# A change to a kernel

A Trainium2 kernel in Tile. Each change is traced through the code before it is run; then its result is given, and at the end why.

## The inputs

From the reference program:

~~~python
D_MODEL = 1024
BATCH = 1
SEQ = 512
DEPTH = 1
NSA_HEADS = 8
NSA_KV_GROUPS = 2
NSA_HEADS_PER_GROUP = NSA_HEADS // NSA_KV_GROUPS
NSA_HEAD_DIM = 64
CMP_BLOCK = 32
CMP_STRIDE = 16
CMP_RATIO = CMP_BLOCK // CMP_STRIDE
CMP_HIDDEN = 256
SLC_BLOCK = 64
SLC_TOPK = 16
WINDOW = 512
Q_BLOCK = 128
GLA_HEADS = 4
GLA_KEY_DIM = 64
GLA_VAL_DIM = 128
GLA_RANK = 16
GLA_TAU = 16.0
GLA_CHUNK = 64
MOE_GROUPS = 4
MOE_EXPERTS_PER_GROUP = 8
MOE_N_EXPERTS = MOE_GROUPS * MOE_EXPERTS_PER_GROUP
MOE_TOPK = 2
MOE_D_FF = 512
ROPE_THETA = 10000.0
EPS = 1e-6
NEG_INF = -1e30
FORCED_SCORE = 1e4
NSA_Q_W = NSA_HEADS * NSA_HEAD_DIM
NSA_KV_W = NSA_KV_GROUPS * NSA_HEAD_DIM
GLA_QK_W = GLA_HEADS * GLA_KEY_DIM
GLA_V_W = GLA_HEADS * GLA_VAL_DIM
IN_SPLITS = (NSA_Q_W,) + (NSA_KV_W,) * 6 + (3 * NSA_HEADS, GLA_QK_W, GLA_QK_W, GLA_V_W, GLA_RANK, GLA_V_W, D_MODEL, D_MODEL)
IN_WIDTH = sum(IN_SPLITS)
kernel_name = "hybrid_nsa_gla_hmoe_block"
~~~

The reference program's inputs, by name, type and shape:

~~~text
x: float32 [1, 512, 1024]
positions: int32 [1, 512]
g_mix: float32 [1, 1024]
w_in: float32 [1, 1024, 4904]
cmp_pos_k: float32 [1, 32, 64]
cmp_w1_k: float32 [1, 2048, 256]
cmp_b1_k: float32 [1, 256]
cmp_w2_k: float32 [1, 256, 64]
cmp_b2_k: float32 [1, 64]
cmp_pos_v: float32 [1, 32, 64]
cmp_w1_v: float32 [1, 2048, 256]
cmp_b1_v: float32 [1, 256]
cmp_w2_v: float32 [1, 256, 64]
cmp_b2_v: float32 [1, 64]
gla_w_a2: float32 [1, 16, 256]
gla_b_a: float32 [1, 256]
gla_norm_g: float32 [1, 512]
w_proj_nsa: float32 [1, 512, 1024]
w_proj_gla: float32 [1, 512, 1024]
w_out: float32 [1, 1024, 1024]
g_ffn: float32 [1, 1024]
w_grp: float32 [1, 1024, 4]
b_grp: float32 [1, 4]
w_exp: float32 [1, 1024, 32]
b_exp: float32 [1, 32]
w_gate: float32 [1, 32, 1024, 512]
w_up: float32 [1, 32, 1024, 512]
w_down: float32 [1, 32, 512, 1024]
g_final: float32 [1024]
~~~

## The kernel

This version passes the check below. Parts that the changes do not touch are left out, as marked.

~~~python
import itertools
import math
from contextlib import ExitStack
import numpy as np
import concourse.bass as bass
import concourse.bacc as bacc
import concourse.tile as tile
from concourse import mybir
from concourse.bass_utils import run_bass_kernel_spmd
F32 = mybir.dt.float32
F32R = mybir.dt.float32r
I32 = mybir.dt.int32
# ... lines 13 to 15 left out
OP = mybir.AluOpType
AX = mybir.AxisListType
PSUM = bass.MemoryType.PSUM
P = 128
T = 512
NT = 4
D = 1024
KD = 8
NE = 32
FF = 512
CAP = 64
EPS = 1e-6
ROOT = D ** -0.5
# ... lines 29 to 39 left out
LEVELS = tuple(range(24, 193, 28))
NSA = (-1, -2, 10, -1, 5, -2, -3, -4, 3, -5, -6, 5, -3, 4, -4, 2, -5, 2, -6, 2, -7, -8, 14, -7, 1, -8, 1,
       -9, -10, 14, -9, 1, -10, 1, -11, -12, 7, -11, 2, -12)
def _w_in_columns():
    r = np.arange
    q = np.concatenate([r(h * 64, h * 64 + 64) for hh in range(4) for h in (hh, hh + 4)])
    chunks = [r(512, 768), r(1304, 1560), r(1560, 1816),
              np.concatenate([r(896, 1024), r(1152, 1280), r(1280, 1304), r(2328, 2344)]),
              r(1816, 2072), r(2072, 2328), r(2344, 2600), r(2600, 2856),
              q[:256], q[256:], np.concatenate([r(768, 896), r(1024, 1152)])]
    chunks += [r(3880 + 256 * i, 4136 + 256 * i) for i in range(4)]
    chunks += [r(2856 + 256 * i, 3112 + 256 * i) for i in range(4)]
# ... lines 52 to 58 stand in the diff
    "M": [("lt", 128), ("wr", 288), ("br", 36), ("i8", 8), ("gffT", 8), ("two", 36)],
}
PK, NPK = {}, {}
for _g, _l in _PACKS.items():
    _o = 0
    for _n, _w in _l:
# ... lines 65 to 67 left out
PK_KEEP = PK["invf"][1]
def _levels():
    return [64, 32, 16, 8, 4, 2, 1]
def build(tc, A, dbg=None):
    nc = tc.nc
    dbg = dbg or {}
    top = ExitStack()
    mm = nc.tensor.matmul
    def pool(name, side, stack=None, **kw):
        return (stack or top).enter_context(tc.tile_pool(name=name, bufs=kw.pop("bufs", 1), side=side,
# ... lines 78 to 83 left out
    nc.sync.dma_start(keep, A["pkE"][:, :PK_KEEP])
    packs = {}
    def cst(n):
        g, o, w = PK[n]
        if g == "E":
            return keep[:, o:o + w] if o < PK_KEEP else packs[g][:, o - PK_KEEP:o - PK_KEEP + w]
        return packs[g][:, o:o + w]
    def load_pack(g, p, tag=None):
        o = PK_KEEP if g == "E" else 0
        packs[g] = p.tile([P, NPK[g] - o], F32, name=tag or "pk" + g)
        nc.sync.dma_start(packs[g], A["pk" + g][:, o:])
# ... lines 95 to 100 left out
    ident = cst("ident")
    E = mybir.EngineType
    Ust = ExitStack()
    upool = pool("upool", "left", Ust)
    Gst = ExitStack()
    gb = pool("decay", "left", Gst)
    r1 = pool("r1", "right")
    wst = pool("wst", "right")
    PSst = ExitStack()
    psz = pool("psz", None, PSst, bufs=2, space=PSUM)
    PS1 = ExitStack()
    psS = pool("psS", None, PS1, bufs=2, space=PSUM)
    psT = pool("psT", None, PS1, bufs=1, space=PSUM)
    psO = pool("psO", None, PS1, bufs=1, space=PSUM)
    uhi = upool.tile([P, KD, T], F32R, name="uhi")
    ulo = upool.tile([P, KD, T], F32R, name="ulo")
    def split(hi, lo, src, lo_engine=nc.vector, gain=None):
        if gain is None:
            nc.scalar.activation(hi, src, AF.Copy)
            lo_engine.tensor_tensor(lo, src, hi.bitcast(F32), op=OP.subtract)
        else:
            nc.scalar.activation(hi, src, AF.Copy, scale=gain)
            nc.vector.scalar_tensor_tensor(lo, src, gain, hi.bitcast(F32), op0=OP.mult, op1=OP.subtract)
    raws = [0]
    def wload(src, K, n, pieces=2, into=None, raws_in=None, gain=None):
        if into:
            hi, lo = (into[0].tile([P, K * n], F32R, name=nm) for nm in into[1:])
        else:
            hi, lo = (wst.tile([P, K * n], F32R, name=nm, bufs=2) for nm in ("whi", "wlo"))
        s = K * n // pieces
        for i in range(pieces):
            c = slice(i * s, (i + 1) * s)
            if raws_in:
                raw = raws_in.tile([P, s], F32, name=f"raw{i}")
            else:
                raw = wst.tile([P, s], F32, name=f"raw{raws[0] % 3}")
# ... lines 137 to 141 left out
    woff = np.cumsum([0] + [1024 * len(c) for c in CHUNKS]).tolist()
    def zload(c, **kw):
        n = len(CHUNKS[c])
        return wload(A["w_in"][woff[c]:woff[c + 1]].rearrange("(p m) -> p m", p=P), KD, n, **kw)
# ... lines 146 to 148 left out
    def z_tok_steps(w, evac, n=256, per=2, into=None):
        hi, lo = w
        for t0 in range(0, NT, per):
            ps = into[t0] if into and t0 in into else psz.tile([P, per, n], F32, name="z")
            for i in range(per):
                ts = slice((t0 + i) * P, (t0 + i + 1) * P)
                for k in range(KD):
                    mm(ps[:, i], uhi[:, k, ts], hi[:, k], start=k == 0, stop=False)
                    mm(ps[:, i], uhi[:, k, ts], lo[:, k], start=False, stop=False)
                    mm(ps[:, i], ulo[:, k, ts], hi[:, k], start=False, stop=k == KD - 1)
                    yield
            evac(t0, ps)
    def z_T_steps(w, half, evac):
        hi, lo = w
        cs = slice(half * P, half * P + P)
        ps = psz.tile([P, T], F32, name="z")
        for k in range(KD):
            mm(ps, hi[:, k, cs], uhi[:, k], start=k == 0, stop=False)
            mm(ps, lo[:, k, cs], uhi[:, k], start=False, stop=False)
            mm(ps, hi[:, k, cs], ulo[:, k], start=False, stop=k == KD - 1)
# ... lines 169 to 173 left out
    R2st = ExitStack()
# ... lines 175 to 196 left out
    for k0, n in FIRST:
        ks = slice(k0, k0 + n)
# ... lines 199 to 219 left out
    for k in range(KD):
        for half in range(2):
            cs = slice(half * P, half * P + P)
# ... lines 223 to 225 left out
    with tc.high_priority(offset=HP):
# ... lines 227 to 246 left out
    tp = psT.tile([P, NT, P], F32, name="T")
    for tt in range(NT):
# ... lines 249 to 277 left out
    cs_ = ep.tile([P, 5, 32], F32, name="cs")
    nc.scalar.activation(sn, ang, AF.Sin)
    nc.scalar.activation(cs_, nn, AF.Sin)
    for tt in range(NT):
# ... lines 282 to 302 left out
    tp = psT.tile([P, NT, P], F32, name="T")
    for tt in range(NT):
# ... lines 305 to 310 left out
        ps = aps[:, hp]
# ... lines 312 to 333 left out
    for half in range(2):
        z_T(w_c1, half, evac_gq)
    X = []
    for kv, half, pe in ((0, 1, "posv"), (1, 0, "posk")):
# ... lines 338 to 352 left out
    with tc.high_priority(offset=HP):
# ... lines 354 to 362 left out
        tp = psT.tile([P, NT, P], F32, name="T")
# ... lines 364 to 371 left out
        vp = psT.tile([P, 64], F32, name="T")
# ... lines 373 to 394 left out
    for half in range(2):
# ... lines 396 to 404 left out
        def f(t0, ps):
            for i in range(2):
                nc.scalar.activation(gvv[:, t0 + i, c0:c0 + 256], ps[:, i], AF.Copy,
                                     scale=rstd[:, t0 + i:t0 + i + 1])
# ... lines 409 to 417 left out
    tp = psT.tile([P, NT, P], F32, name="T")
# ... lines 419 to 456 left out
        ps = psS.tile([P, 8, 2, 64], F32, name="S")
# ... lines 458 to 487 left out
            tp = psT.tile([P, NT, P], F32, name="T")
# ... lines 489 to 494 left out
        def f(t0, ps):
            for i in range(2):
                nc.scalar.activation(Gs[:, t0 + i, c0:c0 + 256], ps[:, i], AF.Copy)
        return f
    def silu_gr(t):
        ts = gp.tile([P, 512], F32, name="tr", bufs=1)
# ... lines 501 to 508 left out
        for half in range(2):
            yield from z_T_steps(w, half, evac)
    def projections():
        todo = [(c, lambda w, e=e: z_tok_steps(w, e)) for c, e in ((4, evac_gv(0)), (5, evac_gv(256)), (6, evac_gr(0)), (7, evac_gr(256)))]
# ... lines 513 to 563 left out
        def f(t, a):
            sp = rp["p"].tile([P, 2, 4, 64], F32R, name="sp", bufs=2)
            a4 = a.rearrange("p (h g) d -> p h g d", g=2)
            nc.scalar.activation(sp[:, :, 0::3], a4, AF.Copy)
            nc.vector.tensor_tensor(sp[:, :, 1:3], a4, sp[:, :, 0::3].bitcast(F32), op=OP.subtract)
            yield
            tp = psT.tile([P, NT, P], F32, name="T")
            s8 = sp.bitcast(F32).rearrange("p h s d -> p (h s d)")
            for j in range(4):
                nc.tensor.transpose(tp[:, j], s8[:, j * P:j * P + P], ident)
            nc.scalar.activation(dst()[:, :, t * P:(t + 1) * P], tp, AF.Copy)
        return f
    def finish_k(t, a):
        ts = slice(t * P, t * P + P)
# ... lines 578 to 582 left out
        tp = psT.tile([P, NT, P], F32, name="T")
# ... lines 584 to 586 left out
        tp = psT.tile([P, NT, P], F32, name="T")
# ... lines 588 to 597 left out
    def ahead_by(n, of=nsa):
# ... lines 599 to 634 left out
    def turned(c):
        tp = psT.tile([P, NT, P], F32, name="T")
        for h in range(4):
            nc.tensor.transpose(tp[:, h], gla[c, "o"][:, h], ident)
        o = oThi[:, :, c * P:c * P + P]
        nc.scalar.activation(o, tp, AF.Copy)
        nc.vector.tensor_tensor(oTlo[:, :, c * P:c * P + P], tp, o.bitcast(F32), op=OP.subtract)
# ... lines 642 to 686 left out
        nc.vector.scalar_tensor_tensor(d, d, 1.0, ps, op0=OP.add, op1=OP.mult)
# ... lines 688 to 694 left out
        nc.vector.scalar_tensor_tensor(d, d, 1.0, ps, op0=OP.add, op1=OP.mult)
# ... lines 696 to 730 left out
        tp = psT.tile([P, NT, P], F32, name="T")
# ... lines 732 to 745 left out
        for tt, br, hp, i, nh, grp in us:
# ... lines 747 to 771 left out
    def transposed(tt, i, nh, pr, grp):
# ... lines 773 to 775 left out
        tp = psT.tile([P, nh * kn, P], F32, name="T")
# ... lines 777 to 780 left out
        if i // nh % 2:
            nc.scalar.activation(dst, tp, AF.Copy)
# ... lines 783 to 791 left out
    def attended(tt):
# ... lines 793 to 796 left out
        nc.scalar.activation(v(oN["hi"]), po_of[tt], AF.Copy)
        nc.vector.tensor_tensor(v(oN["lo"]), po_of[tt], v(oN["hi"]).bitcast(F32), op=OP.subtract)
    ahead_by(16 - FILL0 - (sum(f for f in NSA if f > 0) - 64), gate3)
    fillers = [(lambda i=i: wload(A["w_pg"][i], 4, 512, pieces=4, gain=lambda k: cst("gng")[:, k:k + 1]), lambda w, i=i: proj_steps(w, oThi, oTlo, evac_yb, i))
# ... lines 801 to 803 left out
    def steps():
        yield from gate3
        for i, (_, run) in enumerate(fillers):
            if i + 1 < len(fillers):
                w.append(fillers[i + 1][0]())
            yield from run(w[i])
    todo, done = steps(), [0]
    def fill(upto):
        while done[0] < upto:
            next(todo, None)
            done[0] += 1
    units = []
    for tt in (3, 2, 1, 0):
# ... lines 817 to 821 left out
    first = [n for n, u in enumerate(units) if not n or units[n - 1][0] != u[0]]
# ... lines 823 to 840 left out
    for n, (tt, br, hp, i, nh, grp) in enumerate(units):
        with tc.high_priority(offset=HP):
# ... lines 843 to 845 left out
        with tc.high_priority(offset=HP):
            transposed(tt, i, nh, prs.pop(n), grp)
# ... lines 848 to 854 left out
        if i + nh == 4:
# ... lines 856 to 861 left out
            later.append(fin)
# ... lines 863 to 870 left out
    for i in range(2):
        for _ in proj_steps(wload(A["w_pn"][i], 4, 512), oN["hi"], oN["lo"], evac_ya, i):
# ... lines 873 to 880 left out
    h4 = hpool.tile([P, NT, D], F32, name="h")
    h = [h4[:, t] for t in range(NT)]
    nc.sync.dma_start(h4, A["x"].rearrange("(t p) d -> p t d", p=P))
    W8 = hpool.tile([P, NT, NE // 2, 8], F32R, name="W8")
    val = hpool.tile([P, NT, NE], F32, name="val")
    rstd2 = hpool.tile([P, NT], F32, name="rstd2")
    cint = hpool.tile([P, 1], I32, name="cint")
    wk = pool("work", "right")
    RAst = ExitStack()
    ringA = pool("ring", "right", RAst)
    tiles = [(hpool, f"b{i}", 1, 2) for i in (0, 1)]
    tiles += [(ringA, f"a{i}", 1, 2) for i in (3, 4, 5, 6, 7, 9, 10)] + [(wst, "wlo", 2, 2)] * 2
    EARLY = len(tiles)
    tiles += [(ringA, f"a{i}", 1, 2) for i in range(3)]
# ... lines 895 to 902 stand in the diff
            for k in ks:
                for e in (2 * p, 2 * p + 1):
                    v = A[n][e].rearrange("(p k) f -> p k f", p=P)
                    c = v.shape[1] // 2
                    yield v[:, c * k:c * k + c]
        for p in range(NE // 2):
            yield from rows_of("w_gate", p, range(p > 0, 2))
            yield from rows_of("w_up", p, range(2))
            if p < NE // 2 - 1:
                yield from rows_of("w_gate", p + 1, range(1))
                yield from rows_of("w_down", p, range(2))
        for c0, n in TAIL:
            for e in (NE - 2, NE - 1):
                yield A["w_down"][e].rearrange("(p k) f -> p k f", p=P)[:, :, c0:c0 + n]
    todo = list(pieces())
# ... lines 918 to 923 stand in the diff
        for _ in range(count):
# ... lines 925 to 932 stand in the diff
    def weights():
        taken[0] += 1
        free[0] += 1
        return ready.pop(taken[0] - 1)
    def refill():
        fetch(free[0])
        free[0] = 0
    tokc = wk.tile([P, NT], F32, name="tokc")
    nc.gpsimd.iota(tokc, pattern=[[P, NT]], base=-T, channel_multiplier=1, allow_small_or_imprecise_dtypes=True)
    tokr = wk.tile([P, T], F32, name="tokr")
    nc.gpsimd.iota(tokr, pattern=[[1, T]], base=-T, channel_multiplier=0, allow_small_or_imprecise_dtypes=True)
    for i, f in ((3, 1.0), (7, 0.0)):
        nc.gpsimd.tensor_scalar(W8[:, :, :, i], tokc[:, :, None].to_broadcast([P, NT, NE // 2]), f, 1.0, op0=OP.mult, op1=OP.mult)
    dpool = pool("dram", None, bufs=1, space=bass.MemoryType.DRAM)
    hs = dpool.tile([T, D], F32, name="hs")
    ssq2 = wk.tile([P, NT, 5], F32, name="ssq2")
# ... lines 949 to 953 left out
    vhi = wk.tile([P, 8, P], F32R, name="xb")
    wrs = vhi[:, 4:].rearrange("p a b -> p (a b)")[:, :432].rearrange("p (k n) -> p k n", k=6)
    vhi = vhi[:, :4].rearrange("p (j t) c -> p j t c", j=2)
    vlo = wk.tile([P, 2, 2, P], F32R, name="hdT")
    vT2 = None
    def w_out_done(q, t, ps):
        cq = slice(q * 256, q * 256 + 256)
        d = h[t][:, cq]
        with tc.high_priority(offset=HP):
# ... lines 963 to 966 left out
        with tc.high_priority(offset=HP):
            tp = psT.tile([P, 2, P], F32, name="T")
            for j in range(2):
                nc.tensor.transpose(tp[:, j], d[:, j * P:j * P + P], ident)
            if q < 3:
                hi, lo = (v[:, :, t // 2] for v in (vhi, vlo))
                nc.scalar.activation(hi, tp, AF.Copy)
                nc.vector.tensor_tensor(lo, tp, hi.bitcast(F32), op=OP.subtract)
            else:
                vT = vT2[:, t // 2]
                if t < 2:
                    nc.scalar.activation(vT, tp, AF.Copy)
# ... lines 979 to 987 left out
        for j in range(2):
# ... lines 989 to 994 left out
            else:
                mm(lgs[t], vT[:, j], wr8[:, k], start=False, stop=k == KD - 1, skip_group_check=True)
    loads = ExitStack()
    loads.enter_context(tc.manual_schedule(engines={E.SP}))
    raw_out = []
    for q in range(4):
        w3 = A["w_out"][q].rearrange("p (k n) -> p k n", k=KD)
        if q == 0:
            raw_out.append([wst.tile([P, 4, 256], F32, name=f"raw{i}") for i in (0, 2)])
            for kh in range(2):
                nc.sync.dma_start(raw_out[0][kh], w3[:, 4 * kh:4 * kh + 4])
        else:
            raw = ringA.tile([P, KD, 256], F32, name=f"a{q - 1}")
            nc.sync.dma_start(raw, w3)
            raw_out.append([raw[:, :4], raw[:, 4:]])
    load_pack("M", wst, tag="raw1")
    for i in range(EARLY):
        fetch()
    fetch(2)
    wr8 = cst("wr").rearrange("p (k n) -> p k n", k=KD)
    nc.vector.tensor_tensor(wr8, wr8, cst("gffT")[:, :, None].to_broadcast([P, KD, 36]), op=OP.mult)
    for k, o in enumerate((0, 36)):
        w = wrs[:, :, o:o + 36]
        if k == 0:
# ... lines 1019 to 1029 stand in the diff
    row = lambda i: sm[:, i]
    wide = lambda a, n: a[:, :, None].to_broadcast([P, NT, n])
    tt, red = nc.vector.tensor_tensor, nc.vector.tensor_reduce
    finishing = []
    def advance():
        for g in (finishing[::-1] if q == 3 and kh else list(finishing)):
            if next(g, g) is g:
                finishing.remove(g)
    for q in range(4):
        with tc.manual_schedule(engines={E.PE} if q < 3 else {E.PE, E.Pool}) if True else ExitStack():
            ps2 = [psz.tile([P, 2, 256], F32, name="z") for _ in range(2)]
            for kh in range(2):
                w = wst.tile([P, 2, 4, 256], F32R, name="whi", bufs=2)
# ... lines 1043 to 1045 left out
                for t in (0, 2, 1, 3):
                    ts = slice(t * P, t * P + P)
                    ps = ps2[t // 2][:, t % 2]
                    for k in range(4):
                        mhi, mlo = (m[:, k, ts] for m in Mt[kh])
                        mm(ps, mhi, w[:, 0, k], start=t % 2 == 0 and kh == 0 and k == 0, stop=False, skip_group_check=True)
                        mm(ps, mhi, w[:, 1, k], start=False, stop=False, skip_group_check=True)
# ... lines 1053 to 1059 stand in the diff
                        for tt_ in range(NT):
                            c = tt_ % 2 * 256 + tt_ // 2 * P
                            mm(lgs[tt_], lgTs[:, c:c + P], cst("two")[:72], start=tt_ in (0, 3), stop=False, skip_group_check=True)
                    if kh:
                        finishing.append(w_out_done(q, t, ps))
                        next(finishing[-1])
            while finishing and q == 3:
                advance()
            if q == 3:
                with tc.high_priority(offset=HP):
                    for c in (slice(0, 3), slice(3, 4)):
                        red(row(0)[:, c], ssq2[:, c], axis=AX.X, op=OP.add)
                        nc.gpsimd.tensor_tensor(rstd2[:, c], row(0)[:, c], nhalf[:, c], op=OP.pow)
    ps = psS.tile([P, T], F32, name="S")
# ... lines 1074 to 1077 left out
    tmpr = wk.tile([P, 8, P], F32R, name="xb")
    ltr, onr = tmpr[:, 0], tmpr[:, 1]
    nc.gpsimd.tensor_copy(ltr, cst("lt"))
    nc.gpsimd.tensor_copy(onr, one.to_broadcast([P, P]))
    L = temp(NT, 36)
    for t in range(NT):
        nc.vector.scalar_tensor_tensor(L[:, t], lgs[t], rstd2[:, t:t + 1], cst("br"), op0=OP.mult, op1=OP.add)
    Lg = L[:, :, :4]
    iota = cst("i8")
    def first_max(x, n, m, s1, s2):
        red(m, x, axis=AX.X, op=OP.max)
        tt(s1, x, wide(m, n), op=OP.is_equal)
        nc.vector.scalar_tensor_tensor(s1, s1, -100.0, iota[:, None, :n].to_broadcast([P, NT, n]),
                                       op0=OP.mult, op1=OP.add)
        red(row(1), s1, axis=AX.X, op=OP.min)
        tt(s2, s1, wide(row(1), n), op=OP.is_equal)
# ... lines 1094 to 1098 left out
    gsel = g4[:, 1][:, :, :, None].to_broadcast([P, NT, 4, 8])
# ... lines 1100 to 1108 left out
    tt(e8[:, 2:4], iota[:, None, None].to_broadcast([P, 2, NT, 8]),
       at8[:, :, :2].rearrange("p t c -> p c t")[:, :, :, None].to_broadcast([P, 2, NT, 8]), op=OP.is_equal)
    tt(e8[:, 4], e8[:, 2], e8[:, 3], op=OP.add)
    Sel = tmpr[:, 2].rearrange("p (t g e) -> p t g e", t=NT, g=4)
    over = lambda a: a[:, :, None, :].to_broadcast([P, NT, 4, 8])
# ... lines 1114 to 1116 left out
    rk = psz.tile([P, NT + 1, NE], F32, name="z")
    rkf = rk.rearrange("p t e -> p (t e)")
    mm(rkf[:, :NT * NE], ltr, Sf, start=True, stop=False, skip_group_check=True)
    for t in range(1, NT + 1):
        mm(rkf[:, t * NE:], onr, Sf[:, :(NT + 1 - t) * NE], start=False, stop=t == NT, skip_group_check=True)
# ... lines 1122 to 1125 left out
    tt(row(8), row(7), row(6), op=OP.mult)
# ... lines 1127 to 1134 left out
    for i in range(2):
        for c in range(2):
            nc.gpsimd.tensor_tensor(W8[:, :, :, 4 * i + c].rearrange("p t (g e) -> p t g e", g=4),
                                    parts8[:, i, :, c::2].bitcast(F32)[:, :, None, :].to_broadcast([P, NT, 4, 4]),
                                    g4[:, 1][:, :, :, None].to_broadcast([P, NT, 4, 4]), op=OP.mult)
        nc.gpsimd.tensor_copy(W8[:, :, :, 4 * i + 2], wide(r2[:, i].bitcast(F32), NE // 2))
    slot = cst("slot")
    rows = (slice(0, 64), slice(64, 128))
# ... lines 1143 to 1157 stand in the diff
    nc.vector.tensor_copy(cint, cmax)
    dump("val", val)
    PSst.close()
    PMst = ExitStack()
    pp = pool("psM", None, PMst, space=PSUM)
    while used[0] < SLOTS:
        fetch(1)
# ... lines 1165 to 1197 stand in the diff
        red(s4, tp.rearrange("p i c -> p c i"), axis=AX.X, op=OP.add)
        nc.vector.tensor_copy(cw[:, 1:2], s4[:, 2:3])
        for i in range(2):
            nc.vector.tensor_tensor(cw[rows[i], 0:1], s4[rows[i], i:i + 1], s4[rows[i], 2:3], op=OP.mult)
        idx = None
        if pair > 0:
            idx = wk.tile([P, 1], I32, name="idx", bufs=2)
            nc.vector.tensor_scalar(idx, s4[:, 3:4], float(T), None, op0=OP.add)
        slots[pair] = cw, idx
    def spread(pair):
        nc.vector.tensor_scalar(ohs.rearrange("p t s -> p (t s)"), tokr, slots[pair][0][:, 5:6], None, op0=OP.is_equal)
    def combine(yh, c0):
        cs = slice(c0, c0 + 512)
        for t in range(NT):
            ps = pp.tile([P, 512], F32, name="ccTT"[t], bufs=2)
            for i, y in enumerate(yh):
                mm(ps, ohs[:, t].bitcast(y.dtype), y, start=i == 0, stop=i == len(yh) - 1)
            tt(acc[t][:, cs], acc[t][:, cs], ps, op=OP.add)
    def scaled(y, cw, c0=0):
        hi, lo = (t[:, c0:c0 + y.shape[1]] for t in (yhi, ylo))
        nc.scalar.activation(hi, y, AF.Copy, scale=cw[:, 0:1])
        nc.vector.scalar_tensor_tensor(lo, y, cw[:, 0:1], hi.bitcast(F32), op0=OP.mult, op1=OP.subtract)
        return hi, lo
    oy = wst.tile([P, 2, 512], F32R, name="raw1")
# ... lines 1222 to 1228 stand in the diff
    loads.enter_context(tc.manual_schedule(engines={E.PE}))
    for pair in range(NE // 2):
        last = pair == NE // 2 - 1
        def rest_of(pcw, py, pyh, pair=pair, last=last):
            combine(pyh, 0)
            pyh = scaled(py[:, 512:], pcw)
            yield
            yield
            yield
            combine(pyh, 512)
# ... lines 1239 to 1245 stand in the diff
            if 0 in ks:
                ab[pair, tag] = pp.tile([P, FF], F32, name=tag)
            ps = ab[pair, tag]
            for k in ks:
                if k % 4 == 0:
# ... lines 1251 to 1275 stand in the diff
            cw = slots[pair][0]
            between = rest_of(*before)
            for tag, k in [("g", k) for k in range(4, KD, 2)] + [("u", k) for k in range(0, KD, 2)]:
                up_proj(tag, (k, k + 1))
                next(between, None)
        sl = wk.tile([P, FF], F32, name="pkM")
# ... lines 1282 to 1287 stand in the diff
                pass
            order.close()
        if not last:
            tp = pp.tile([P, 4, P], F32, name="T", bufs=2)
            for j in range(4):
                nc.tensor.transpose(tp[:, j], sl[:, j::4], ident)
            hdT = sl.rearrange("p (j s) -> p j s", j=4)
            nc.vector.tensor_copy(hdT[:, :2], tp[:, :2])
# ... lines 1296 to 1303 stand in the diff
                    w = [weights() for _ in range(2)]
                for half in range(2):
                    hs_ = slice(half * 512, half * 512 + 512)
                    for i in range(2):
                        mm(y[rows[i], hs_], hdT[:, j, rows[i]], w[i][:, j % 2, hs_], start=j == 0, stop=j == 3)
                if j % 2:
                    refill()
                if j == 1 and pair + 2 < NE // 2:
# ... lines 1312 to 1325 stand in the diff
                nc.tensor.transpose(tp, sl[:, j::4], ident)
                if j % 2:
                    nc.scalar.activation(hdT[:, j], tp, AF.Copy)
                else:
                    nc.vector.tensor_copy(hdT[:, j], tp)
            ss3 = wk.tile([P, NT, 3], F32, name="ss3")
            nc.vector.memset(ss3[:, :, 1:2], EPS)
            rs3 = wk.tile([P, 2, NT], F32, name="rs3")
            gh2 = [ringA.tile([P, 2, D], F32, name=n) for n in ("a3", "a4")]
            gh = [gh2[t // 2][:, t % 2] for t in range(NT)]
            def scale_of(t):
                ts = slice(t, t + 1)
                nc.gpsimd.tensor_tensor(rs3[:, 0, ts], rs3[:, 0, ts], ss3[:, t, 2:], op=OP.add)
                nc.gpsimd.tensor_tensor(rs3[:, 1, ts], rs3[:, 0, ts], nhalf[:, ts], op=OP.pow)
                return rs3[:, 1, ts]
            def down(i):
                c0, n = TAIL[i]
                yt = pp.tile([P, n], F32, name="guy"[i])
                w = [weights() for _ in range(2)]
                for j in range(4):
                    for r in range(2):
                        mm(yt[rows[r]], hdT[:, j, rows[r]], w[r][:, j], start=j == 0, stop=j == 3)
                o = slice(c0 % 512, c0 % 512 + n)
                def high():
                    nc.scalar.activation(yhi[:, o], yt, AF.Copy, scale=cw[:, 0:1])
                def low():
                    nc.vector.scalar_tensor_tensor(ylo[:, o], yt, cw[:, 0:1], yhi[:, o].bitcast(F32), op0=OP.mult, op1=OP.subtract)
                return high, low
            def spread_out(i, tags, per):
                c0, n = TAIL[i]
                o = slice(c0 % 512, c0 % 512 + n)
                out = []
                for t in range(NT):
                    if t % per == 0:
                        ps = pp.tile([P, per, n], F32, name=tags[t], **({} if tags[t] in "guy" else dict(bufs=2)))
                    for v, y in enumerate((yhi, ylo)):
                        mm(ps[:, t % per], ohs[:, t].bitcast(y.dtype), y[:, o], start=v == t % per == 0,
                           stop=v == 1 and t % per == per - 1, skip_group_check=True)
                    out.append(ps[:, t % per])
                return out
            def add_of(i, t, ps):
                cs = slice(TAIL[i][0], sum(TAIL[i]))
                tt(acc[t][:, cs], acc[t][:, cs], ps, op=OP.add)
            def square(t, half):
                jk = wk.tile([P, 512], F32, name="pkM")
                nc.scalar.activation(jk, acc[t][:, 512 * half:512 * half + 512], AF.Square, scale=ROOT,
                                     accum_out=ss3[:, t, 2 * half:2 * half + 1])
            def scaled_out(t, r):
                nc.scalar.activation(gh[t][:, :512], gh[t][:, :512], AF.Copy, scale=r)
                nc.vector.scalar_tensor_tensor(gh[t][:, 512:], acc[t][:, 512:], r, gfin[:, 512:], op0=OP.mult, op1=OP.mult)
                nc.sync.dma_start(A["out"][t * P:(t + 1) * P, :], gh[t])
            loads.enter_context(tc.manual_schedule(engines={E.Activation, E.DVE}))
            high, low = down(0)
            high(), low()
            high, low = down(1)
            p0 = spread_out(0, "ccTT", 1)
            high1, low1 = down(2)
            high()
            for t in range(NT):
                add_of(0, t, p0[t])
                nc.gpsimd.tensor_tensor(gh[t][:, :512], acc[t][:, :512], gfin[:, :512], op=OP.mult)
# ... lines 1387 to 1411 left out
    Ost = ExitStack()
    op_ = pool("over", "left", Ost)
    oq = pool("psV", None, Ost, bufs=2, space=PSUM)
    nmax = nc.values_load(cint[0:1, 0:1], min_val=0, max_val=T)
    with tc.If(nmax > CAP):
        wov = op_.tile([P, NT, NE], F32, name="wov")
        w16 = lambda t: t.rearrange("p t (c i) -> p t c i", i=2)
        wf = W8.bitcast(F32)
        wsum = op_.tile([P, NT, NE], F32, name="wsum")
        nc.vector.tensor_tensor(w16(wsum), wf[:, :, :, :2], wf[:, :, :, 4:6], op=OP.add)
        nc.vector.scalar_tensor_tensor(wov, val, CAP - 1000.0, wsum, op0=OP.is_ge, op1=OP.mult)
        vT4 = [wst.tile([P, 4, T], F32, name=n, bufs=2) for n in ("whi", "wlo")]
        vf = r1.tile([P, KD, P], F32, name="s2")
        for t in range(NT):
            hx = wst.tile([P, D], F32, name="raw0")
            nc.sync.dma_start(hx, hs[t * P:(t + 1) * P, :])
            nc.vector.tensor_scalar(vf, hx.rearrange("p (a k) -> p k a", k=KD), rstd2[:, t:t + 1], None, op0=OP.mult)
            for k0 in (0, 4):
                tp = oq.tile([P, NT, P], F32, name="a")
                for k in range(4):
                    nc.tensor.transpose(tp[:, k], vf[:, k0 + k], ident)
                nc.vector.tensor_tensor(vT4[k0 // 4][:, :, t * P:t * P + P], tp,
                                        cst("gff8")[:, k0:k0 + 4, None].to_broadcast([P, 4, P]), op=OP.mult)
        with tc.For_i(0, NE) as e:
            W = {}
            for n, k in (("w_gate", KD), ("w_up", KD), ("w_down", 4)):
                W[n] = op_.tile([P, k, 4096 // k], F32, name=n)
                nc.sync.dma_start(W[n], A[n][bass.ds(e, 1)].rearrange("o (p k) f -> p (o k) f", p=P))
# ... lines 1440 to 1442 left out
            for j in range(4):
                a = oq.tile([P, T], F32, name="a")
                b = oq.tile([P, T], F32, name="b")
                for k in range(KD):
                    mm(a, W["w_gate"][:, k, j::4], vT4[k // 4][:, k % 4], start=k == 0, stop=k == KD - 1)
                for k in range(KD):
                    mm(b, W["w_up"][:, k, j::4], vT4[k // 4][:, k % 4], start=k == 0, stop=k == KD - 1)
                nc.scalar.activation(hd4[:, j], a, AF.Silu)
                nc.vector.tensor_tensor(hd4[:, j], hd4[:, j], b, op=OP.mult)
            for t in range(NT):
                for half in range(2):
                    hs = slice(half * 512, half * 512 + 512)
                    a = oq.tile([P, T], F32, name="a")
                    for j in range(4):
                        mm(a, hd4[:, j, t * P:t * P + P], W["w_down"][:, j, hs], start=j == 0, stop=j == 3)
                    nc.vector.scalar_tensor_tensor(acc[t][:, hs], a, wc[:, t:t + 1], acc[t][:, hs], op0=OP.mult, op1=OP.add)
        gh2 = [r1.tile([P, 2, D], F32, name=n) for n in ("s3", "s4")]
        gh = [gh2[t // 2][:, t % 2] for t in range(NT)]
        for t in range(NT):
            nc.vector.tensor_tensor(gh[t], acc[t], gfin, op=OP.mult)
# ... lines 1463 to 1465 left out
            nc.sync.dma_start(A["out"][t * P:(t + 1) * P, :], gh[t])
    Ost.close()
    top.close()
def pack(inputs):
    f = lambda n: np.ascontiguousarray(np.asarray(inputs[n]))
    x = f("x")[0]
    d = {"x": x, "xT": np.ascontiguousarray(x.T.reshape(KD, P, T).transpose(1, 0, 2))}
    w_in = f("w_in")[0]
    d["w_in"] = np.concatenate([np.ascontiguousarray(
        w_in[:, c].reshape(KD, P, len(c)).transpose(1, 0, 2)).reshape(-1) for c in CHUNKS])
    pos = f("positions")[0]
    pi = np.zeros((P, 5), pos.dtype)
    pi[:, :4] = pos.reshape(NT, P).T
    for g in range(2):
        pi[64 + g * 31:64 + g * 31 + 31, 4] = pos[16 * np.arange(31) + 31]
    d["pos"] = pi
    wpn = f("w_proj_nsa")[0].reshape(2, 4, 64, D).transpose(0, 2, 1, 3).reshape(P, 4, D)
    halves = lambda w: np.ascontiguousarray(np.stack([w[:, :, :512], w[:, :, 512:]])).reshape(2, P, -1)
    d["w_pn"] = halves(wpn)
    d["w_pg"] = halves(f("w_proj_gla")[0].reshape(4, P, D).transpose(1, 0, 2))
    wo = f("w_out")[0].reshape(KD, P, 4, 256).transpose(2, 1, 0, 3)
    d["w_out"] = np.ascontiguousarray(wo).reshape(4, P, -1)
    for n in "kv":
        d["w1" + n] = np.ascontiguousarray(f("cmp_w1_" + n)[0].reshape(16, P, 256).transpose(1, 0, 2))
    pk = {g: np.zeros((P, n), np.float32) for g, n in NPK.items()}
    def put(n, a):
        g, o, w = PK[n]
        a = np.asarray(a)
        pk[g][:a.shape[0], o:o + w] = a.reshape(a.shape[0], w)
    put("gmix", f("g_mix")[0].reshape(KD, P).T)
    put("ba", f("gla_b_a")[0].reshape(2, P).T)
    for n in "kv":
        put("pos" + n, f("cmp_pos_" + n)[0].reshape(16, 2, 64).transpose(1, 2, 0).reshape(P, 16))
        put("b2" + n, np.repeat(f("cmp_b2_" + n), P, 0))
        put("w2" + n, f("cmp_w2_" + n)[0].reshape(2, P, 64).transpose(1, 0, 2))
    put("b1", np.repeat(np.stack([f("cmp_b1_v")[0], f("cmp_b1_k")[0]]), 64, 0))
    put("wa2", np.concatenate([f("gla_w_a2")[0]] * 3))
# ... lines 1503 to 1508 stand in the diff
    put("hmask", np.stack([i < 64, i >= 64], 1))
    half = np.arange(32, dtype=np.float32) / np.float32(32)
    inv = (np.float32(1) / np.float32(10000.0) ** half).astype(np.float32)
    put("invf", np.repeat(inv[None], P, 0))
    row = i % 62
    put("rowmask", np.stack([row < 31, row >= 31], 1))
    put("scan", np.repeat((np.arange(T) % P != 0)[None], P, 0))
    n62 = np.arange(62) % 31
    ok = (16 * n62[None, None] + 31) <= (np.arange(NT)[None, :, None] * P + i[:, None, None])
    put("cmpm", np.where(ok, 0.0, BIG).astype(np.float32))
    put("ok0", ok[:, 0])
    cm = np.zeros((P, T), np.float32)
    cm[:, 384:] = np.where(i[None] <= i[:, None], 0.0, BIG)
    put("cm", cm)
    put("gng", f("gla_norm_g")[0].reshape(4, P).T)
    put("lt", i[:, None] < i[None])
    put("slot", np.repeat(np.arange(64)[None] - 1000.0, P, 0))
    put("i8", np.repeat(np.arange(8)[None] * 1.0, P, 0))
    put("two", np.concatenate([np.eye(36)] * 2))
    for g, a in pk.items():
# ... lines 1529 to 1535 stand in the diff
    nc = bacc.Bacc("TRN2", target_bir_lowering=False, num_devices=1,
                   dynamic_dma_scratch_size=1024)
    A = {n[3:]: nc.dram_tensor(n, a.shape, mybir.dt.from_np(a.dtype), kind="ExternalInput").ap()
         for n, a in arrays.items()}
    A["out"] = nc.dram_tensor("out", (T, D), F32, kind="ExternalOutput").ap()
    with tile.TileContext(nc, schedule_with_timeline_sim=True) as tc:
        build(tc, A)
    r = run_bass_kernel_spmd(nc, [arrays], core_ids=[0])
    return r.results[0]["out"].reshape(1, T, D)
~~~

## The check

Each version is built for the chip and then run in the instruction-level simulator with its race detector on. The run must end, and the outputs must be finite and agree with the reference within bounds. A version can fail by a data race, a semaphore race, a deadlock, NaN or inf, wrong values, a read of memory that it has not written, or a refusal by the build. The simulator fills memory that was never written with NaN and refuses most reads of bytes that still belong to an earlier tile. Tile gives a tile its slot at its first write; tiles of one tag take their slots in the order in which the code first writes them, while other ready work may be reordered; a deadlock over slots is found when the kernel is built. The race detector takes semaphore waits and drains, with what follows from them, as order. Queue order serves between TensorE's matmuls and transposes, except in the row-tile case below; on another engine it does not order a compute instruction's write after an earlier compute instruction's read, whatever the distance. It also counts as data races, when nothing orders them, two engines on one PSUM bank and 32-partition quadrant, reads included; two matmuls from different row tiles of one tiling mode into one bank and quadrant; and two Pool instructions in which different Q7 cores both read or both write the same 16 partitions, the cores being counted from each operand's start partition. A wait on an engine's compute instruction covers its earlier compute instructions. Most reads of SBUF or PSUM bytes last written under another tensor's name are refused, padding included.

## Change 1, to the kernel above

~~~diff
--- before.py
+++ after.py
@@ -52,7 +52,7 @@
     return chunks
 CHUNKS = _w_in_columns()
 _PACKS = {
-    "E": [("gmix", 8), ("ident", 128), ("slot", 64), ("gff8", 8), ("none", 8), ("invf", 32), ("rowmask", 2), ("posv", 16), ("posk", 16),
+    "E": [("gmix", 8), ("ident", 128), ("slot", 64), ("gff8", 8), ("gfT", 8), ("invf", 32), ("rowmask", 2), ("posv", 16), ("posk", 16),
           ("b1", 256), ("b2v", 64), ("b2k", 64), ("w2v", 128), ("w2k", 128)],
     "G": [("ba", 2), ("hmask", 2), ("wa2", 256), ("scan", 512)],
     "A": [("cmpm", 248), ("ok0", 62), ("cm", 512), ("gng", 4)],
@@ -895,8 +895,14 @@
     for i in (2, 4):
         tiles += [(wst, "whi", 2, 2)] + [(r1, f"s{j}", 1, 2) for j in (i, (i + 1) % 5)]
     tiles[EARLY:EARLY] = [(r1, "s5", 1, 2), (r1, "s1", 1, 2)]
+    tiles += [((wk, "xb"), (wst, "raw2"))]
     SLOTS = len(tiles)
     ring = []
+    class Parts:
+        def __init__(self, tiles, n):
+            self.tiles, self.n = tiles, n
+        def __getitem__(self, at):
+            return self.tiles[at[1] // self.n][(at[0], at[1] % self.n) + at[2:]]
     TAIL = ((0, 512), (512, 256), (768, 256))
     def pieces():
         def rows_of(n, p, ks):
@@ -918,6 +924,12 @@
     ready, at, used, taken, free = {}, [0], [0], [0], [0]
     def load(i, t):
         k, n = todo[i].shape[1:]
+        if isinstance(t, tuple):
+            both = [x[:, :k // 2 * n].rearrange("p (k f) -> p k f", k=k // 2) for x in t]
+            for j, x in enumerate(both):
+                nc.sync.dma_start(x, todo[i][:, k // 2 * j:k // 2 * (j + 1)])
+            ready[i] = Parts(both, k // 2)
+            return
         ready[i] = t[:, :k * n].rearrange("p (k f) -> p k f", k=k)
         nc.sync.dma_start(ready[i], todo[i])
     def fetch(count=1):
@@ -925,8 +937,12 @@
             if at[0] == len(todo):
                 return
             if used[0] == len(ring) and tiles:
-                p_, tag, b, n = tiles.pop(0)
-                ring.append(p_.tile([P, n * 1024], F32, name=tag, bufs=b))
+                place = tiles.pop(0)
+                if len(place) == 2:
+                    ring.append(tuple(p_.tile([P, 1024], F32, name=tag) for p_, tag in place))
+                else:
+                    p_, tag, b, n = place
+                    ring.append(p_.tile([P, n * 1024], F32, name=tag, bufs=b))
             load(at[0], ring[used[0] % SLOTS])
             at[0] += 1
             used[0] += 1
@@ -1019,11 +1035,12 @@
             nc.scalar.activation(w, wr8[:, :6], AF.Copy)
         else:
             nc.vector.tensor_tensor(w, wr8[:, :6], wrs[:, :, :36].bitcast(F32), op=OP.subtract)
-    tmp, used_ = wk.tile([P, D], F32, name="xa"), [0]
+    tmp, used_ = [wk.tile([P, 512], F32, name=n) for n in ("xl", "xh")], [0, 0]
     def temp(*shape):
         n = math.prod(shape)
-        t = tmp[:, used_[0]:used_[0] + n]
-        used_[0] += n
+        i = int(used_[0] + n > 512)
+        t = tmp[i][:, used_[i]:used_[i] + n]
+        used_[i] += n
         names = " ".join("abc"[:len(shape)])
         return t.rearrange(f"p ({names}) -> p {names}", **dict(zip("abc", shape)))
     sm = temp(9, NT)
@@ -1053,7 +1070,7 @@
                         mm(ps, mlo, w[:, 0, k], start=False, stop=kh == 1 and k == 3, skip_group_check=True)
                     advance()
                     if q == 3 and kh and t == 0:
-                        lgTs = tmp[:72, 512:]
+                        lgTs = tmp[1][:72]
                         nc.vector.tensor_copy(lgTs, lgT)
                         vT2 = wk.tile([P, 2, 2, P], F32, name="hdT")
                     if q == 3 and kh and t == 2:
@@ -1143,15 +1160,16 @@
     fl2 = lambda t: t.rearrange("p a b -> p (a b)")
     def ranks(c):
         nc.vector.scalar_tensor_tensor(val[:, :, c], S4[:, :, c], -1000.0, rk[:, :NT, c], op0=OP.mult, op1=OP.add)
-    def one_hot(quad):
-        oh = wst.tile([P, NT, 4, CAP], F32R, name="raw2")
-        for t in range(NT):
-            tt(oh[:, t], slot[:, None, :].to_broadcast([P, 4, CAP]),
-               val[:, t, 4 * quad:4 * quad + 4][:, :, None].to_broadcast([P, 4, CAP]), op=OP.is_equal)
-        return oh
+    def one_hot(oh, pair, ts=slice(0, NT)):
+        n = ts.stop - ts.start
+        tt(oh[:, ts], slot[:, None, None, :].to_broadcast([P, n, 2, CAP]),
+           val[:, ts, 2 * pair:2 * pair + 2][:, :, :, None].to_broadcast([P, n, 2, CAP]), op=OP.is_equal)
     with tc.high_priority(offset=HP), tc.manual_schedule(engines={E.DVE}):
         ranks(slice(0, 4))
-        oh = one_hot(0)
+        ohp = [wk.tile([P, NT, 2, CAP], F32R, name=n) for n in ("pkM", "hdT")]
+        one_hot(ohp[0], 0, slice(0, 2))
+        one_hot(ohp[0], 0, slice(2, NT))
+        one_hot(ohp[1], 1)
         ranks(slice(4, NE))
     cmax = wk.tile([P, 1], F32, name="cmax")
     red(cmax, rk[:, NT], axis=AX.X, op=OP.max)
@@ -1165,33 +1183,34 @@
     for t in range(NT):
         nc.sync.dma_start(hs[t * P:(t + 1) * P, :], h[t])
     def gather_rows(pair):
-        nc.gpsimd.indirect_dma_start(out=rows_in, out_offset=None, in_=hs[:, :],
+        nc.gpsimd.indirect_dma_start(out=rows_f, out_offset=None, in_=hs[:, :],
                                      in_offset=bass.IndirectOffsetOnAxis(ap=slots[pair][1][:, :1], axis=0),
                                      bounds_check=T - 1, oob_is_err=False)
     def turn_rows(pair):
-        xs[pair] = wk.tile([P, KD, P], F32, name="x" + "ab"[pair % 2])
         tp = pp.tile([P, KD, P], F32, name="y")
         for k in range(KD):
-            nc.tensor.transpose(tp[:, k], rows_in[:, k::KD], ident)
+            nc.tensor.transpose(tp[:, k], rows_f[:, k::KD], ident)
         return tp
-    def turned(pair, tp):
-        for ks in ((slice(0, 4), slice(4, 8)) if pair == 0 else (slice(0, 8),)):
-            nc.vector.tensor_tensor(xs[pair][:, ks], tp[:, ks], cst("gff8")[:, ks, None].to_broadcast([P, ks.stop - ks.start, P]), op=OP.mult)
+    def turned(pair, tp, half):
+        x = wk.tile([P, 4, P], F32, name="x" + "lh"[half])
+        xs.setdefault(pair, []).append(x)
+        ks = slice(4 * half, 4 * half + 4)
+        nc.vector.tensor_tensor(x, tp[:, ks], cst("gff8")[:, ks, None].to_broadcast([P, 4, P]), op=OP.mult)
     def first_rows():
         for half in range(2):
             cs = slice(half * 512, half * 512 + 512)
             ps = pp.tile([P, 512], F32, name="cT"[half], bufs=2)
             for t in range(NT):
-                mm(ps, fl2(oh[:, t, :2]).bitcast(F32), h[t][:, cs], start=t == 0, stop=t == NT - 1)
+                mm(ps, fl2(ohp[0][:, t]).bitcast(F32), h[t][:, cs], start=t == 0, stop=t == NT - 1)
             if half == 0:
-                nc.scalar.activation(rows_in[:, cs], ps, AF.Copy)
+                nc.scalar.activation(rows_f[:, cs], ps, AF.Copy)
             else:
-                nc.vector.tensor_copy(rows_in[:, 512:768], ps[:, :256])
-                nc.scalar.activation(rows_in[:, 768:], ps[:, 256:], AF.Copy)
+                nc.vector.tensor_copy(rows_f[:, 512:768], ps[:, :256])
+                nc.scalar.activation(rows_f[:, 768:], ps[:, 256:], AF.Copy)
     def slots_of(pair):
         tp = pp.tile([P, 2, 4], F32, name="c", bufs=2)
         for t in range(NT):
-            mm(tp.rearrange("p i c -> p (i c)"), fl2(oh[:, t, pair % 2 * 2:pair % 2 * 2 + 2]), W8[:, t, pair],
+            mm(tp.rearrange("p i c -> p (i c)"), fl2((ohp[pair] if pair < 2 else ohr)[:, t]), W8[:, t, pair],
                start=t == 0, stop=t == NT - 1)
         cw = wk.tile([P, 6], F32, name="cw", bufs=4)
         s4 = cw[:, 2:]
@@ -1222,7 +1241,9 @@
     ohs, yhi = oy[:, 0].rearrange("p (t s) -> p t s", t=NT), oy[:, 1]
     ylo = None
     acc = h
-    rows_in = wst.tile([P, D], F32, name="raw0")
+    rows_in = wst.tile([P, D], F32R, name="raw0")
+    rows_f = rows_in.bitcast(F32)
+    ohr = rows_in[:, :512].rearrange("p (t e c) -> p t e c", t=NT, e=2)
     before = None
     slots, xs = {}, {}
     ab, halves = {}, {}
@@ -1239,7 +1260,8 @@
             if not last:
                 tp = turn_rows(pair + 1)
                 spread(pair)
-                turned(pair + 1, tp)
+                turned(pair + 1, tp, 0)
+                high.append(tp)
                 return
             spread(pair)
         def up_proj(tag, ks, pair=pair):
@@ -1251,25 +1273,32 @@
                     halves[tag] = [weights() for _ in range(2)]
                 w = halves[tag]
                 for i in range(2):
-                    mm(ps[rows[i]], xs[pair][:, k, i * CAP:i * CAP + CAP], w[i][:, k % 4], start=k == 0, stop=k == KD - 1)
+                    mm(ps[rows[i]], xs[pair][k // 4][:, k % 4, i * CAP:i * CAP + CAP], w[i][:, k % 4], start=k == 0, stop=k == KD - 1)
                 if k % 4 == 3:
                     refill()
-        order = ExitStack()
-        if pair == NE // 2 - 2:
-            gfin = wst.tile([P, D], F32, name="raw2")
-            nc.sync.dma_start(gfin, A["gfin"])
+        order, high = ExitStack(), []
+        if last:
+            gfin = wst.tile([P, D], F32, name="raw0")
+            for half in range(2):
+                ps = pp.tile([P, 4, P], F32, name="c", bufs=2)
+                for j in range(4):
+                    mm(ps[:, j], cst("gfT")[:, 4 * half + j:4 * half + j + 1].to_broadcast([P, P]), ident, start=True, stop=True)
+                nc.scalar.activation(gfin[:, half * 512:half * 512 + 512], ps.rearrange("p j c -> p (j c)"), AF.Copy)
         if pair == 0:
             order.enter_context(tc.manual_schedule(engines={E.Activation, E.DVE}))
         if pair == 0:
             first_rows()
-            turned(0, turn_rows(0))
+            tp = turn_rows(0)
+            turned(0, tp, 0)
+            turned(0, tp, 1)
             slots_of(0)
             slots_of(1)
             gather_rows(1)
             for tag, k in [("g", k) for k in range(0, KD, 2)] + [("u", k) for k in range(0, KD, 2)]:
                 up_proj(tag, (k, k + 1))
                 if (tag, k) == ("u", 4):
-                    turned(1, turn_rows(1))
+                    high.append(turn_rows(1))
+                    turned(1, high[0], 0)
             cw = slots[0][0]
             ylo = wk.tile([P, 512], F32R, name="hdT")
         else:
@@ -1282,6 +1311,9 @@
         nc.scalar.activation(sl, ab[pair, "g"], AF.Silu, scale=cw[:, 1:2])
         if not last:
             tt(sl, sl, ab[pair, "u"], op=OP.mult)
+            turned(pair + 1, high[0], 1)
+            if pair + 2 < NE // 2:
+                one_hot(ohr, pair + 2)
             up_proj("g", range(4), pair + 1)
         else:
             for _ in between:
@@ -1296,8 +1328,6 @@
             nc.scalar.activation(hdT[:, 2:], tp[:, 2:], AF.Copy)
             if 0 < pair < NE // 2 - 2:
                 slots_of(pair + 2)
-            if pair == 0:
-                oh = one_hot(1)
             y = pp.tile([P, D], F32, name="y")
             for j in range(4):
                 if j % 2 == 0:
@@ -1312,14 +1342,12 @@
                     if pair == 0:
                         slots_of(2)
                     gather_rows(pair + 2)
-                    if pair % 2 and pair + 3 < NE // 2:
-                        oh = one_hot((pair + 3) // 2)
             if pair == 0:
                 spread(0)
             order.close()
             before = (cw, y, scaled(y[:, :512], cw))
         else:
-            hdT = wk.tile([P, 4, P], F32, name="xb")
+            hdT = wk.tile([P, 4, P], F32, name="xl")
             for j in range(4):
                 tt(sl[:, j::4], sl[:, j::4], ab[pair, "u"][:, j::4], op=OP.mult)
                 tp = pp.tile([P, P], F32, name="Tc"[j % 2], bufs=2)
@@ -1503,6 +1531,7 @@
     put("wr", np.concatenate([f("w_grp")[0], f("w_exp")[0]], 1).reshape(KD, P, 36).transpose(1, 0, 2))
     put("gff8", f("g_ffn")[0].reshape(P, KD))
     put("gffT", f("g_ffn")[0].reshape(KD, P).T)
+    put("gfT", f("g_final").reshape(KD, P).T)
     put("br", np.repeat(np.concatenate([f("b_grp")[0], f("b_exp")[0]])[None], P, 0))
     i = np.arange(P)
     put("ident", np.eye(P))
@@ -1529,7 +1558,6 @@
         d["pk" + g] = a
     for n in ("w_gate", "w_up", "w_down"):
         d[n] = f(n)[0]
-    d["gfin"] = np.repeat(f("g_final")[None], P, 0)
     return d
 def kernel(**inputs):
     arrays = {"in_" + n: a for n, a in pack(inputs).items()}
~~~

### Trace

1. The hunks in order.
- `_PACKS`: "none" becomes "gfT", still 8 columns.
- Ring: one more place, `((wk, "xb"), (wst, "raw2"))`, and a `Parts` class.
- `load`: two DMAs for a tuple place. `fetch`: builds the tuple.
- `tmp`: one tile "xa" becomes "xl" and "xh" of 512 each; `temp` picks one. `lgTs` becomes `tmp[1][:72]`.
- `one_hot`: per pair. Pairs 0 and 1 go in wk "pkM" and "hdT", later pairs in `ohr`.
- `turned`: split into halves "xl"/"xh"; gathers and transposes go through `rows_f`.
- `rows_in`: F32R on wst "raw0", with `ohr` its first 512 columns.
- `gfin`: moves from "raw2" by DMA to wst "raw0", made by matmuls in the last pair.
- Last `hdT`: "xb" becomes "xl". Host: "gfT" added, "gfin" input dropped.

2. Pack. "gfT" takes 8 columns where "none" did, so every offset, and `PK_KEEP = PK["invf"][1]`, stays. It lies before "invf", hence in `keep`, and lives to the end. `put("gfT", ...)` gives entry [p, k] = g_final[128k + p].

3. Ring indices. A gate piece is [P, 4, 512]; the tuple holds two [P, 2, 512]. `w[i][:, k % 4]` with k = 3 goes to tile 1, row 1. A down piece is [P, 2, 1024], so k // 2 = 1; `w[i][:, j % 2, hs_]` with j = 1 goes to tile 1, row 0, columns `hs_`. A tail piece [P, 4, 256] takes 512 of each 1024. All agree with `Parts(both, k // 2)`.

4. Does the "xb" place arrive too early? It is the last of `tiles`, popped in `while used[0] < SLOTS`, which follows `ranks(slice(4, NE))` and the rank matmuls on `tmpr`. On tag "xb" the first writes run `vhi`, `tmpr`, then the ring. "raw2" had `raw_out[0]` before it, read in the w_out loop; its later owners in the old code, the one-hots and `gfin`, are gone. Both halves can be granted, and each reload takes the oldest consumed place.

5. `tmp`. `sm = temp(9, NT)` uses 36 of tile 0. `lgTs` covers all of tile 1, as it covered columns 512 and up before; its reads come before the routing temporaries. Some `temp` calls are left out, so their placement cannot be counted.

6. First one-hots. `ohp[0]` is [P, 4, 2, 64] = 512 columns on "pkM"; its last read is `slots_of(0)`, before the first `sl` on that tag. `ohp[1]` on "hdT" is last read by `slots_of(1)`, before `ylo` is first written. `vT2`, the previous "hdT", fed the `lgs` matmuls, which end before L. No cycle.

7. `xs` halves: is "xl" of pair + 1 written while pair still reads its own? In `rest_of` three yields precede `combine(pyh, 512)`. The calls of `next` come after g4, g6, u0 and u2, so the fourth resumes after `up_proj("u", (2, 3))`, the last reader of half 0. Then `turned(pair + 1, tp, 0)` writes "xl". Half 1 is written after u6, the last reader of "xh", and `up_proj("g", range(4), pair + 1)` needs only half 0. For pair 0 half 0 comes after ("u", 4). `high` is bound anew each trip before the generator reaches the append. The PSUM "y" tile is read for the last time by half 1, before the code writes the next "y".

8. `ohr` against the gather. In pair 0: `gather_rows(1)`, `turn_rows(1)` reads `rows_f`, `one_hot(ohr, 2)` writes 512 columns, `slots_of(2)` reads them, `gather_rows(2)` overwrites. A middle trip is the same with `slots_of(pair + 2)`. Pair 13 makes the one-hot of 15; pair 14 makes none. One tile, so Tile orders every step. `rows_f` is a bitcast of the same tile, first filled by `first_rows` in both halves.

9. `gfin` values. out[m, n] = sum over p of gfT[p, c] · ident[p, n] = g_final[128c + n], for each m, which is the row broadcast wanted. Each [P, 4, P] fits one "c" bank, and every matmul is a group by itself, so a later `start` clears only bits, as the Trainium skill's PSUM page says.

10. `gfin` slot. Its first write is in pair 15; `rows_in`, the earlier "raw0", was last read by `turn_rows(15)` in pair 14. So the slot is granted there. Who takes "raw0" next, and is `gfin` finished by then? After the pair loop, in `tc.If(nmax > CAP)`, stands `hx = wst.tile([P, D], F32, name="raw0")`, written by `nc.sync.dma_start(hx, hs[t * P:(t + 1) * P, :])`. Tag "raw0" carries no `bufs` at any printed place, and `pool` defaults to `bufs` 1: there is one slot.

11. Further down the same If is `nc.vector.tensor_tensor(gh[t], acc[t], gfin, op=OP.mult)`. That is a read of `gfin` after `hx` is written. A tile's slot is given back only after all its accessors, this one included. So the first `hx` (t = 0) waits for `gfin`'s release. The read of `gfin` needs `acc[t]` as updated in the `For_i`, which multiplies by `vT4`, made from `vf`, made from `hx`. That closes a cycle: `hx` write → `gfin` release → `gh` multiply → `acc` → `vT4` → `hx`.

12. Can the scheduler avoid it? The multiply cannot move ahead of the expert loop, since it reads `acc[t]`, and the If is scheduled as one unit. Whether the branch is taken at run time does not matter, because slots are allotted when the kernel is built. Before the change `gfin` lay on "raw2" and "raw0" held `rows_in`, finished well before, so `hx` had a free slot. The left-out lines 1387 to 1411 precede the If and cannot remove the printed later read.

13. Of the other If tiles, those on "whi", "wlo" and r1 "s2", "s3", "s4" belong to ring places whose last reads are in the pair loop, so they add no cycle. The last `hdT` on "xl" follows all reads of `xs[15][0]`, which also closes.

14. Weighing. The ring, halves and one-hots hold as printed. The certain fault is "raw0": `gfin` is still to be read when `hx` wants its only slot. It is met while the kernel is built, on every schedule, before any value is computed. The forecast is a deadlock over slots.

Verdict before the run: it deadlocks (chance of passing: 4 in 100).

### Result

The version deadlocked.

~~~text
DeadlockException: Deadlock detected!
Tile raw0_6987 (needed by I-6988, InstDMACopy from kernel.py::1455) is waiting for a slot of tag 'raw0' (without tag= or offset=, a tile's tag is its name) of pool 'wst' (bufs=1); all of that tag's slots are held by raw0_6737.
If the tiles on a line above must be live at the same time, raise bufs= for their tag or give some of them another tag.
  line 1569, in kernel: with tile.TileContext(nc, schedule_with_timeline_sim=True) as tc:
~~~

## Trying a fix

Steps 10 to 12 found it: raw0_6987 is `hx`, raw0_6737 is `gfin`, with bufs=1 on 'raw0'. `hx` needs a slot outside the cycle. Tag "raw2" supplies one: its ring half is spent after the pair loop, and `gfin` has left it.

~~~diff
--- before.py
+++ after.py
@@ -1452,5 +1452,5 @@
         vf = r1.tile([P, KD, P], F32, name="s2")
         for t in range(NT):
-            hx = wst.tile([P, D], F32, name="raw0")
+            hx = wst.tile([P, D], F32, name="raw2")
             nc.sync.dma_start(hx, hs[t * P:(t + 1) * P, :])
             nc.vector.tensor_scalar(vf, hx.rearrange("p (a k) -> p k a", k=KD), rstd2[:, t:t + 1], None, op0=OP.mult)
~~~

The first `hx` then waits only for the ring half on "raw2", whose readers precede the If, so the cycle opens. Both tiles hold 1024 columns, so space stays equal. No left-out line between the pair loop and the multiply likely claims "raw2", since `gfin` held it there before the change. The remaining risk is a race or wrong values in the pair loop, which the build failure could have hidden; the trace found none. Chance of passing: 84 in 100.

The patched version was refused by the build.

~~~text
DOES NOT COMPILE: [INTERNAL_ERROR] [NCC_INLA001] Unhandled exception with message: === BIR verification failed ===
Reason: Instruction output is consumed by FP32r matmult I-4783 but is not rounded to FP32r
Instruction: I-4647
Opcode: Activation
Instruction Source: (Activation: I-4647)Source Kernel "kernel:"File "kernel.py",line 1206
Output index: 0
Argument AP:
Access Pattern: [[1024,128],[1,512]]
Offset: 0
Memory Location: {raw0_4637}@SB<0,167904>(128x4096)#Internal DebugInfo: <raw0_4637||[128, 1024]>
[cut]
~~~

### A second try, on top of the first

The deadlock is gone, and a build refusal that it hid now shows. Activation I-4647, line 1206, writes `rows_f[:, cs]`, columns 0 to 511 of raw0_4637, as plain F32 token values. FP32r matmult I-4783 reads that tile; `slots_of` through `ohr` is the only FP32r reader printed. The gather of I-4647's rows finishes before `one_hot(ohr, 2)` rewrites the columns with rounded values, so the verifier likely judges by location, not by last writer. The change set this off by laying `ohr` over `rows_in`. The token rows must stay unrounded, and the shared space must stay. One repair is therefore to make the reader plain F32: both operands of the `slots_of` matmul, as `first_rows` already does with `ohp[0]`. No other printed tile mixes the two in this way. The message is cut after its Memory Location line.

~~~diff
--- before.py
+++ after.py
@@ -1211,5 +1211,5 @@
         tp = pp.tile([P, 2, 4], F32, name="c", bufs=2)
         for t in range(NT):
-            mm(tp.rearrange("p i c -> p (i c)"), fl2((ohp[pair] if pair < 2 else ohr)[:, t]), W8[:, t, pair],
+            mm(tp.rearrange("p i c -> p (i c)"), fl2((ohp[pair] if pair < 2 else ohr)[:, t]).bitcast(F32), W8[:, t, pair].bitcast(F32),
                start=t == 0, stop=t == NT - 1)
         cw = wk.tile([P, 6], F32, name="cw", bufs=4)
~~~

No printed FP32r matmul then reads raw0_4637, so its F32 writes by `first_rows` and the gather need no rounding. The products stay correct: the one-hots are 0 or 1, and each part in `W8` is kept whole. Tile counts, slots and bytes do not change. The remaining risk is a further refusal in the cut message, or a race or wrong value that the build never reached; the plain F32 matmul form itself is already used in the kernel. Chance of passing: 82 in 100.

The patched version passed the check.

The patched version passed, in the simulator only, not on a chip. Both faults are cured; `hx` on "raw2" waits for the readers of the ring half there, which stand before the If. The second patch gives up the FP32r form of the `slots_of` matmul, also for pairs 0 and 1, whose `ohp` tiles hold only rounded values. I-4647's rows go through no gather: `turn_rows(0)` reads them. That left-out lines spare "raw2", and that the verifier judges by location, were guesses.

## Why change 1 failed

A tile's slot is released only after all of its accessors; that is Tile's rule. With one slot, a later tile of the tag may therefore not feed any access of the earlier one. Before the change the rule was kept: `gfin` lay on "raw2", and `rows_in`, on "raw0", was last read in the pair loop.

The second fault follows a rule that the refusal gives: an Activation's output that an FP32r matmul consumes must be written rounded to FP32r. Before the change `rows_in` was an F32 tile read by plain F32 transposes only, and the one-hots had an F32R tile of their own on "raw2". Laying `ohr` over `rows_in` put unrounded token rows and an FP32r operand in one tile. In code order `one_hot(ohr, pair + 2)` rewrites the 512 columns before `slots_of` reads them, so the refused write is not the one whose values that matmul takes. The refusal fits a check by location, and a plain F32 reader meets it.

On a chip. The build stops while the instructions are being ordered, so no program exists and nothing reaches a chip.

The trace in hindsight. The forecast of a deadlock over slots was right, and steps 10 and 11 decided it. Step 14 went too far in saying that the ring, halves and one-hots hold as printed: step 8 followed the order of reads and writes on the `rows_in` tile and left its dtypes out. An F32 write and an FP32r read of one tile made the build refuse the version once the deadlock was gone.

Of the others, step 7 holds on a recount: the fourth `next`, after u2, resumes into `combine(pyh, 512)`. In step 8, pair 13 does make the one-hot of pair 15. Step 5 left the placement of unseen `temp` calls open. The first run stopped in the build, so it computed none of the values that steps 2 to 9 argue about; the pass of the patched version bears on them together, and on none of them alone.

To carry over. When a change moves a long-lived tile to a tag with one slot, look for every later tile of that tag, conditional blocks included, and check whether any access of the moved tile depends on that later tile's write. When it lays two uses over one tile, check the dtypes of the writes and matmul reads as well as their order.
